# A change to a kernel

A Trainium2 kernel in raw Bass. Each change is traced through the code before it is run; then its result is given, and at the end why.

## The inputs

From the reference program:

~~~python
D_MODEL = 1024
BATCH = 1
SEQ = 256
DEPTH = 2
N_MIXERS = 2
SB_HEADS = 16
SB_HEAD_DIM = D_MODEL // SB_HEADS
Q_BLOCK = 128
RET_HEADS = 8
RET_QK_DIM = D_MODEL // RET_HEADS
RET_V_DIM = 2 * RET_QK_DIM
RET_CHUNK = 128
ROPE_BASE = 10000.0
N_EXPERTS = 16
N_GROUPS = 4
EXPERTS_PER_GROUP = N_EXPERTS // N_GROUPS
TOP_K = 2
D_EXPERT = D_MODEL // 2
N_SB = (DEPTH + 1) // 2
N_RET = DEPTH // 2
DEEPNORM_ALPHA = (2 * DEPTH) ** 0.25
DEEPNORM_BETA = (8 * DEPTH) ** -0.25
LN_EPS = 1e-5
DEPTH_2 = 1
SSM_WIDTH = D_MODEL // 2
SSM_GROUP = 16
SSM_GROUPS = SSM_WIDTH // SSM_GROUP
SSM_STATE = 64
DT_MIN = 1e-3
DT_MAX = 1e-1
ATTN_HEADS = 8
ATTN_KV_HEADS = 2
HEAD_DIM = 64
ATTN_WIDTH = ATTN_HEADS * HEAD_DIM
IDX_HEADS = 8
IDX_DIM = 32
TOPK_MAX = 256
ROPE_THETA = 10000.0
NEG_BIG = -1e30
PEER_HEADS = 8
PEER_KEYS = 128
PEER_EXPERTS = PEER_KEYS * PEER_KEYS
PEER_KEY_DIM = 128
PEER_TOPK = 16
PEER_CHUNK = 128
NORM_EPS = 1e-6
IN_WIDTH = sum(IN_SPLITS)
_drawn_inputs = setup_inputs
def setup_inputs(seed=0):
    out = dict(first_inputs(seed))
    for name, value in second_inputs(seed + 1).items():
        if name != "x":
            out[name + "_2"] = value
    return out
def setup_inputs(seed=0):
    import zlib
    import numpy as np
    out = dict(_drawn_inputs(seed))
    spreads = {}
    factors = {'ret_gn_g': 2.8,
     'a_re_2': 200.0,
     'norm_f_g_2': 22.945,
     'a_im_2': 30.376,
     'log_dt_2': 30.824,
     'b_re_2': 37.92,
     'b_im_2': 37.152,
     'c_re_2': 35.232,
     'c_im_2': 38.168}
    for name, (base, spread) in spreads.items():
        noise = np.random.default_rng([zlib.crc32(name.encode()), seed]).standard_normal(out[name].shape)
        drawn = base * np.exp(spread * noise) if base else spread * noise
        out[name] = __import__('jax').numpy.asarray(drawn.astype(out[name].dtype))
    for name, factor in factors.items():
        out[name] = (out[name] * factor).astype(out[name].dtype)
    return out
~~~

## The kernel

This version passes the check below. Parts that the changes do not touch are left out, as marked.

~~~python
from contextlib import ExitStack
import concourse.bass as bass
import numpy as np
from concourse import mybir
from concourse.alu_op_type import AluOpType as ALU
F32 = mybir.dt.float32
I32 = mybir.dt.int32
BF16 = mybir.dt.bfloat16
F32R = mybir.dt.float32r
U32 = mybir.dt.uint32
ACT = mybir.ActivationFunctionType
AX = mybir.AxisListType
P = 128
T = 256
TT = T // P
D = 1024
# ... lines 17 to 23 stand in the diff
RMS_EPS = 1e-6
SB_HEADS = 16
SB_DIM = D // SB_HEADS
RET_HEADS = 8
RET_V = 2 * D // RET_HEADS
EXPERTS = 16
GROUPS = 4
PER_GROUP = EXPERTS // GROUPS
# ... lines 32 to 40 left out
START = {}
# ... lines 42 to 45 left out
CHUNKS = _n
# ... lines 47 to 52 left out
class Core:
    def __init__(self, nc, ctx, inputs):
        self.nc = nc
        self.ctx = ctx
        self.A = inputs
        self.fetched = 0
        self.bank = ctx.enter_context(nc.psum_tensor("bank", [P, 8, 512], F32))
        self.consts = self.sb("consts", [P, 7, P])
        self.ident = self.consts[:, 0, :]
        self.tri_neg = self.consts[:, 1, :]
        self.ones_neg = self.consts[:, 2, :]
# ... lines 64 to 70 left out
        self.landed = [nc.alloc_semaphore(f"landed{s}") for s in range(RING)]
        self.chunk_used = nc.alloc_semaphore("chunk_used")
# ... lines 73 to 75 left out
    def sb(self, name, shape, dt=F32):
        return self.ctx.enter_context(self.nc.sbuf_tensor(name, shape, dt))
# ... lines 78 to 87 left out
    def step(self, ins):
        self.n += 1
        ins.then_inc(self.sem, 1)
        return ins
    def settle(self):
        self.eng.wait_ge(self.sem, self.n)
    def do(self, ins):
        self.step(ins)
        self.settle()
def fetch_chunks(sp, K, upto):
    upto = min(upto, CHUNKS)
    for n in range(K.fetched, upto):
        if n >= RING:
            sp.wait_ge(K.chunk_used, n - RING + 1)
        size = SHORT.get(n, CHUNK)
        sp.dma_start(K.ring[:, n % RING, 0:size], K.A["stream"][n, :, 0:size]).then_inc(K.landed[n % RING], 16)
    K.fetched = max(K.fetched, upto)
def wait_chunk(pe, K, n):
    pe.wait_ge(K.landed[n % RING], 16 * (n // RING + 1))
def feature_product(pe, K, n, xT, bank0, slot=None, land=None):
    if n is not None:
        slot, land = n % RING, 16 * (n // RING + 1)
# ... lines 110 to 116 left out
def token_product(pe, K, n, xT, banks, cols=COLS, kt=KD, start=True, stop=True):
    wait_chunk(pe, K, n)
    w = K.ring[:, n % RING, 0:kt * cols].rearrange("p (k c) -> p k c", k=kt)
    for tt in range(TT):
# ... lines 121 to 124 left out
def load_stage(K, scope):
    nc = K.nc
    K.ring = scope.enter_context(nc.sbuf_tensor("ring", [P, RING, CHUNK], F32))
    K.silu_c = scope.enter_context(nc.sbuf_tensor("silu_c", [P, KD], F32))
    K.c_wide = scope.enter_context(nc.sbuf_tensor("c_wide", [P, KD, P], F32))
# ... lines 130 to 132 left out
        def _(sp):
            sp.dma_start(K.silu_c[:], K.A["c_cols"]).then_inc(c_in, 16)
            fetch_chunks(sp, K, RING)
        @block.scalar
        def _(act):
            act.dma_start(K.consts[:], K.A["consts"]).then_inc(K.loaded, 16)
            act.dma_start(K.x[:], K.A["x_tokens"]).then_inc(K.loaded, 16)
            act.wait_ge(c_in, 16)
            act.activation(K.silu_c[:], K.silu_c[:], ACT.Silu).then_inc(act_done, 1)
        @block.vector
        def _(dve):
            dve.wait_ge(act_done, 1)
            dve.tensor_copy(K.c_wide[:], K.silu_c[:].unsqueeze(2).to_broadcast([P, KD, P])).then_inc(wide_done, 1)
            dve.wait_ge(wide_done, 1)
class AdaLN:
    def __init__(self, K, name):
        self.K, self.name, self.row = K, name, ADA_ROW[name]
        self.bias_in, self.h_ready, self.turned, self.evac = (
            K.sem(f"{name}_{s}") for s in ("bias_in", "h", "turned", "evac"))
# ... lines 152 to 157 left out
        K, n0 = self.K, START[self.name]
# ... lines 159 to 169 left out
        K, n0 = self.K, START[self.name]
# ... lines 171 to 176 left out
        for tt in range(TT):
# ... lines 178 to 185 left out
        def _(sp):
            fetch_chunks(sp, K, next_start(name) + RING)
        @block.scalar
        def _(act):
            ada.bias(act, slice(0, 3 * D))
            evacuate_turned(act, K, ada.turned, ada.evac)
        @block.tensor
        def _(pe):
            ada.tensor(pe)
        @block.vector
        def _(dve):
            ada.vector(dve, Chain(dve, K.sem(f"{name}_dve")), 1)
    ada.h_scope.close()
def turn_tokens(pe, K, h, h_ready, turned):
    for tt in range(TT):
# ... lines 201 to 210 left out
def layer_norm_stage(K, name, row, project, following=None):
# ... lines 212 to 216 left out
        sb = lambda n, s: stage.enter_context(nc.sbuf_tensor(f"{name}_{n}", s, F32))
# ... lines 218 to 222 left out
        def _(sp):
            sp.dma_start(g_row[:], K.A["ln_g"][row:row + 1, :].to_broadcast([P, D])).then_inc(rows_in, 16)
            sp.dma_start(b_row[:], K.A["ln_b"][row:row + 1, :].to_broadcast([P, D])).then_inc(rows_in, 16)
            if ada:
                fetch_chunks(sp, K, next_start(following) + RING)
        @block.tensor
        def _(pe):
            if project is not None:
                project(pe)
            if ada:
                ada.tensor(pe, y_read)
# ... lines 234 to 272 left out
def stick_breaking_stage(K):
    nc = K.nc
    n0 = START["sb_in"]
    W = T + P
    act_done, dve_done, q_zeroed, zeroed = (K.sem(f"sb_{s}") for s in ("act_done", "dve_done", "q_zeroed", "v_zeroed"))
    with ExitStack() as stage:
        sb = lambda n, s: stage.enter_context(nc.sbuf_tensor(f"sb_{n}", s, F32))
        oT = sb("oT", [P, KD, T])
        heads = stage.enter_context(ExitStack())
        sb = lambda n, s: heads.enter_context(nc.sbuf_tensor(f"sb_{n}", s, F32))
# ... lines 283 to 285 left out
        with nc.Block() as block:
            @block.sync
            def _(sp):
                fetch_chunks(sp, K, START["sb_out"] + RING)
            @block.gpsimd
            def _(pool):
                pool.memset(vz[:], 0.0).then_inc(zeroed, 1)
# ... lines 293 to 303 left out
            def empty(eng, i, done):
# ... lines 305 to 309 left out
                for j in range(6):
# ... lines 311 to 318 left out
                    for half in range(2):
                        lo = half * SB_DIM
# ... lines 321 to 330 left out
            def _(act):
                empty(act, 0, act_done)
            @block.vector
            def _(dve):
                dve.memset(qz[:], 0.0).then_inc(q_zeroed, 1)
                empty(dve, 1, dve_done)
# ... lines 337 to 432 left out
def moe_stage(K, layer, ada, following=None):
    nc = K.nc
    h = ada.h
    name = f"moe{layer}"
    n0, n_end = START[name], next_start(name)
    s_ = lambda s: K.sem(f"{name}_{s}")
    small_in, logits_made, exp_ready, exp_made, group_ready, ranks_made, weights_ready, flag_ready = (
        s_(s) for s in ("small_in", "logits", "exp_ready", "exp_made", "group", "ranks", "weights", "flag"))
    silu_done, prod_done, hidden_done, chain, spread, copied = (
# ... lines 442 to 455 stand in the diff
        pairs = sb("pairs", [P, TT * GROUPS, 6])
        col = sb("col", [P, 9, TT])
        grp = sb("grp", [P, 4, TT, GROUPS])
        group = sb("group", [P, TT, GROUPS])
        rank_in = sb("rank_in", [P, TT, GROUPS])
        order = sb("order", [P, GROUPS])
        flag = sb("flag", [P, 1], I32)
        top = sb("top", [P, TT, 8])
        top_i = sb("top_i", [P, TT, 8], U32)
        top_f = sb("top_f", [P, TT, 8])
        pick = sb("pick", [P, 2, EXPERTS])
        comb = sb("comb", [P, TT, P])
# ... lines 468 to 474 stand in the diff
                                   router_b[:].unsqueeze(1).to_broadcast([P, TT, EXPERTS]), ALU.add))
            c.do(dve.tensor_reduce(col[:, 0, :], lg[:], AX.X, ALU.max))
            dve.tensor_tensor(pr[:], lg[:], bc(col[:, 0, :], EXPERTS), ALU.subtract).then_inc(exp_ready, 1)
            dve.wait_ge(exp_made, 1)
            c.do(dve.tensor_reduce(col[:, 1, :], ex[:], AX.X, ALU.add))
# ... lines 480 to 491 left out
            dve.tensor_tensor(group[:], grp[:, 2, :, :], bc(col[:, 3, :], GROUPS), ALU.is_equal).then_inc(group_ready, 1)
# ... lines 493 to 520 left out
        def combine(dve, c):
            for tt in range(TT):
                for m in range(2):
                    c.step(dve.tensor_scalar(pick[:, m, :], K.iota[:, 0:EXPERTS], top_f[:, tt, m:m + 1],
                                             col[:, 6 + m, tt:tt + 1], ALU.is_equal, ALU.mult))
# ... lines 526 to 674 stand in the diff
            def down(slot, land, e_parity, start, stop):
                pe.wait_ge(K.landed[slot], land)
                w = K.ring[:, slot, :].rearrange("p (k c) -> p k c", k=4)
                for tt in range(TT):
                    for k in range(4):
                        for dh in range(2):
# ... lines 681 to 683 left out
                last.then_inc(K.chunk_used, 1)
            pe.wait_ge(weights_ready, 1)
            for tt in range(TT):
                last = pe.transpose(K.bank[:, 1, tt * P:(tt + 1) * P], comb[:, tt, :], K.ident)
            last.then_inc(made, 1)
            pe.wait_ge(wide_ready, 1)
            for n in range(EXPERTS // 2):
                if n >= 4:
                    pe.wait_ge(copied, n - 3)
# ... lines 693 to 696 left out
            pe.wait_ge(silu_done, 2)
            feature_product(pe, K, n0 + 2, K.hT, 4)
            pe.wait_ge(prod_done, 2)
            feature_product(pe, K, n0 + 3, K.hT, 6)
            pe.wait_ge(hidden_done, 1)
            pe.wait_ge(copied, 8)
            down((n0 + 4) % RING, 16 * ((n0 + 4) // RING + 1), 0, True, False)
            with pe.Fori(0, LOOPS) as i:
# ... lines 705 to 711 stand in the diff
                    feature_product(pe, K, None, K.hT, 6, slot[1], land[1])
                    pe.wait_ge(hidden_done, 2 * i + (2 + r))
                    down(slot[2], land[2], 1 - r, False, False)
            pe.wait_ge(hidden_done, EXPERTS)
            down((n_end - 1) % RING, 16 * ((n_end - 1) // RING + 1), 1, False, True)
        def scalar_dense(act):
            def silu_gate(e, gate_chunks):
                act.wait_ge(K.chunk_used, gate_chunks)
                for j in range(2):
                    if not (isinstance(e, int) and e == 0):
                        act.wait_ge(prod_done, 2 * e - 1 + j)
                    act.activation(gated[:, j, :], K.bank[:, 4 + j, :], ACT.Silu).then_inc(silu_done, 1)
            for n in range(EXPERTS // 2):
                act.wait_ge(spread, n + 1)
                act.activation(w_all[:, 2 * n:2 * n + 2, :], K.bank[:, n % 4, :].rearrange("p (e t) -> p e t", e=2),
                               ACT.Copy, scale=-1.0).then_inc(copied, 1)
# ... lines 728 to 732 left out
        def vector_dense(dve, c):
            def make_hidden(e, parity, up_chunks):
# ... lines 735 to 745 left out
                dve.tensor_tensor(hid[:, parity, :, :], prod[:], w.unsqueeze(1).to_broadcast([P, 4, T]),
                                  ALU.mult).then_inc(hidden_done, 1)
            combine(dve, c)
            dve.wait_ge(made, 1)
            dve.tensor_tensor(diag[:], K.bank[:, 1, 0:T].unsqueeze(1).to_broadcast([P, EXPERTS, T]),
                              K.ident[:, 0:EXPERTS].unsqueeze(2).to_broadcast([P, EXPERTS, T]),
                              ALU.mult).then_inc(wide_ready, 1)
# ... lines 753 to 757 left out
        with nc.Block() as block:
            @block.sync
            def _(sp):
                sp.dma_start(router[:], K.A["router_w"]).then_inc(small_in, 16)
                sp.dma_start(router_b[:], K.A["router_b"].to_broadcast([P, EXPERTS])).then_inc(small_in, 16)
                LOOPS = (n_end - n0 - RING) // RING
                assert K.fetched == n0 + RING and (n_end - n0) % RING == 0
# ... lines 765 to 772 stand in the diff
            def _(pe):
                pe.wait_ge(small_in, 32)
                for tt in range(TT):
                    for k in range(KD):
                        last = pe.matmul(K.bank[:, 0, tt * EXPERTS:(tt + 1) * EXPERTS], K.hT[:, k, tt * P:(tt + 1) * P],
# ... lines 778 to 784 left out
                pe.matmul(K.bank[:, 3, 0:GROUPS], K.ones_neg, group[:, 1, :], start=False, stop=True).then_inc(ranks_made, 1)
# ... lines 786 to 822 left out
def retention_stage(K):
    nc = K.nc
    n0 = START["ret_in"]
    s_ = lambda s: K.sem(f"ret_{s}")
# ... lines 827 to 829 left out
    var_ready, std_ready, out_ready, turned, oT_ready, gate_ready = (
        s_(s) for s in ("var", "std", "out", "turned", "oT", "gate"))
    with ExitStack() as stage:
        sb = lambda n, s, dt=F32: stage.enter_context(nc.sbuf_tensor(f"ret_{n}", s, dt))
        qkT = sb("qkT", [P, 2 * KD, T])
        heads = stage.enter_context(ExitStack())
        sb = lambda n, s, dt=F32: heads.enter_context(nc.sbuf_tensor(f"ret_{n}", s, dt))
# ... lines 837 to 845 left out
        with nc.Block() as block:
# ... lines 847 to 849 left out
            def _(sp):
                sp.dma_start(pos, K.A["positions"].to_broadcast([P, T])).then_inc(pos_in, 16)
                sp.dma_start(freq[:], K.A["inv_freq"]).then_inc(pos_in, 16)
                sp.dma_start(decay[:], K.A["decay"]).then_inc(small_in, 16)
                sp.dma_start(o[:, 1, :], K.A["ret_gn_g"].to_broadcast([P, 2 * D])).then_inc(gn_in, 16)
                fetch_chunks(sp, K, START["ret_out"] + RING)
# ... lines 856 to 874 left out
            def source(j, i):
# ... lines 876 to 892 left out
            def _(dve):
# ... lines 894 to 907 left out
                for j in range(12):
# ... lines 909 to 916 left out
                    else:
                        dve.wait_ge(act_done, j + 1)
                        dve.wait_ge(gn_in, 16)
                        cols = slice((j - 8) * 512, (j - 7) * 512)
# ... lines 921 to 949 left out
            def _(act):
                for h in range(RET_HEADS):
                    act.wait_ge(o_made, h + 1)
                    act.activation(o[:, :, h * RET_V:(h + 1) * RET_V], obank(h).rearrange("p (t e) -> p t e", t=TT),
                                   ACT.Copy).then_inc(o_copied, 1)
                act.wait_ge(var_ready, 1)
                act.activation(std[:], mv[:, :, :, 1], ACT.Sqrt, bias=eps[:]).then_inc(std_ready, 1)
# ... lines 957 to 1000 left out
            def _(act):
                for b in range(0, 8, 2):
                    act.wait_ge(turned, b + 1)
                    act.activation(qkT[:, 2 * b:2 * b + 2, :], K.bank[:, b, :].rearrange("p (k t) -> p k t", k=2), ACT.Copy)
            @block.vector
            def _(dve):
                for b in range(1, 8, 2):
                    dve.wait_ge(turned, b + 1)
                    dve.tensor_copy(qkT[:, 2 * b:2 * b + 2, :], K.bank[:, b, :].rearrange("p (k t) -> p k t", k=2))
# ... lines 1010 to 1016 left out
def rms_norm_turn_stage(K, name, gain, before=None, keep=None, out=None):
    nc = K.nc
    row_in, chain, ss_ready, std_ready, h_ready, turned, evac = (
        K.sem(f"{name}_{s}") for s in ("row_in", "dve", "ss", "std", "h", "turned", "evac"))
    with ExitStack() as stage, nc.Block() as block:
        sb = lambda n, s: stage.enter_context(nc.sbuf_tensor(f"{name}_{n}", s, F32))
# ... lines 1023 to 1025 left out
        def _(sp):
            sp.dma_start(g_row[:], K.A[gain].to_broadcast([P, D])).then_inc(row_in, 16)
            if out is not None:
                sp.wait_ge(h_ready, TT)
                sp.dma_start(out, h[:]).then_inc(K.stored, 16)
                sp.wait_ge(K.stored, 16)
# ... lines 1032 to 1042 left out
            def _(pe):
                turn_tokens(pe, K, h, h_ready, turned)
# ... lines 1045 to 1060 left out
def projection_and_s5_stage(K, S):
    nc = K.nc
    n0 = START["in2"]
    act_done, dve_done, swapped, rotated, rope_in, zeroed, chain, gates_done, pool_chain = (
        K.sem(f"in2_{s}") for s in ("act_done", "dve_done", "swapped", "rotated", "rope_in", "zeroed", "dve", "gates", "pool"))
    s_ = lambda s: K.sem(f"s5_{s}")
    small_in, trig_ready, trig_done, b_ready, turned, b_copied = (
        s_(s) for s in ("small_in", "trig_ready", "trig_done", "b_ready", "turned", "b_copied"))
    bu_made, w_used, s_ready, y_made, y_taken, tab_ready, tab_done = (
        s_(s) for s in ("bu_made", "w_used", "s_ready", "y_made", "y_taken", "tab_ready", "tab_done"))
    NT = S5_TILES
    with ExitStack() as stage, nc.Block() as block:
# ... lines 1073 to 1075 left out
        sb = lambda n, s: stage.enter_context(nc.sbuf_tensor(f"s5_{n}", s, F32))
# ... lines 1077 to 1267 left out
        def take(dve, c, n):
            dve.wait_ge(y_made, 4 * n + 4)
            dve.scalar_tensor_tensor(y[:, n, :], S.uT[:, n, :], d_skip[:, n:n + 1], K.bank[:, 4 + n % 2, 0:T],
                                     ALU.mult, ALU.add).then_inc(y_taken, 1)
        def s5_vector_start(dve, c):
            C = lambda i: col[:, i, :]
# ... lines 1274 to 1350 left out
        def _(pe):
            project_tensor(pe)
            s5_tensor(pe)
        @block.scalar
        def _(act):
            s5_scalar_start(act)
            project_scalar(act)
            s5_scalar(act)
        @block.vector
        def _(dve):
            c = Chain(dve, chain)
            s5_vector_start(dve, c)
            project_vector(dve, c)
            s5_vector(dve, c)
SEL = 64
TAKEN = -3e38
def sparse_attention_stage(K, S):
    nc = K.nc
    s_ = lambda s: K.sem(f"dsa_{s}")
    idx_made, relu_done, score_ready, score_masked, pick_ready, pick_masked, chain = (
        s_(s) for s in ("idx_made", "relu", "score", "score_masked", "pick", "pick_masked", "dve"))
    l_made, l_used, max_ready, exp_done, p_ready, turned, pT_ready, o_made, o_copied = (
        s_(s) for s in ("l_made", "l_used", "max", "exp", "p", "turned", "pT", "o_made", "o_copied"))
    with ExitStack() as stage, nc.Block() as block:
        sb = lambda n, s, dt=F32: stage.enter_context(nc.sbuf_tensor(f"dsa_{n}", s, dt))
# ... lines 1376 to 1471 left out
        def _(dve):
# ... lines 1473 to 1523 left out
            def take(n):
                tt, j = units[n]
                dve.wait_ge(o_made, n + 1)
                dve.tensor_copy(S.yaT[:, j, tt * P:(tt + 1) * P], K.bank[:, 4 + n % 2, 0:P]).then_inc(o_copied, 1)
# ... lines 1528 to 1534 left out
def join_stage(K, S):
    nc = K.nc
    s_ = lambda s: K.sem(f"join_{s}")
    gelu_done, sig_done, y_ready, chain, m_ready, turned, evac = (
        s_(s) for s in ("gelu", "sig", "y", "dve", "m", "turned", "evac"))
    with ExitStack() as stage, nc.Block() as block:
# ... lines 1541 to 1543 left out
        def _(sp):
            fetch_chunks(sp, K, next_start("w_out2") + RING)
        @block.scalar
        def _(act):
            act.activation(S.yT[:], S.yT[:], ACT.Gelu_apprx_tanh).then_inc(gelu_done, 1)
            act.wait_ge(K.chunk_used, n_glu + 1)
            act.activation(sig[:], K.bank[:, 0:2, :].rearrange("p b (c t) -> p (b c) t", c=2), ACT.Sigmoid).then_inc(sig_done, 1)
            evacuate_turned(act, K, turned, evac)
# ... lines 1552 to 1576 left out
        def _(dve):
# ... lines 1578 to 1581 left out
            product = lambda b: K.bank[:, b:b + 4, :].rearrange("p (t b) c -> p t (b c)", t=TT)
# ... lines 1583 to 1594 left out
        sb = lambda n, s: scope.enter_context(nc.sbuf_tensor(n, s, F32))
# ... lines 1596 to 1605 left out
PK_HEADS = 8
PK = 128
TOP = 16
U_SLOTS = 4
V_SLOTS = 3
def peer_query_stage(K, scores):
    nc = K.nc
    n_wq, n_keys = START["peer_wq"], START["peer_keys"]
# ... lines 1614 to 1619 stand in the diff
                feature_product(pe, K, n_wq + j, K.hT, 2 * j)
            wait_chunk(pe, K, n_keys)
            keys = K.ring[:, n_keys % RING, 0:2048].rearrange("p (m n) -> p m n", n=PK)
            for n in range(8):
                tt, g = n // 4, n % 4
                for done in (act_done, dve_done):
                    done_to = max(g, n // 2) + 1
                    pe.wait_ge(done, done_to)
# ... lines 1628 to 1634 left out
        def _(act):
            for j in range(4):
                act.wait_ge(K.chunk_used, n_wq + j + 1)
                act.activation(qT[:, 4 * j:4 * j + 2, :], tiles(2 * j), ACT.Copy).then_inc(act_done, 1)
            for n in range(0, 8, 2):
                act.wait_ge(s_made, n + 1)
                act.activation(scores[:, n // 4, n % 4 * 512:(n % 4 + 1) * 512], K.bank[:, n, :], ACT.Copy)
        @block.vector
        def _(dve):
            for j in range(4):
                dve.wait_ge(K.chunk_used, n_wq + j + 1)
                dve.tensor_copy(qT[:, 4 * j + 2:4 * j + 4, :], tiles(2 * j + 1)).then_inc(dve_done, 1)
            for n in range(1, 8, 2):
                dve.wait_ge(s_made, n + 1)
                dve.tensor_copy(scores[:, n // 4, n % 4 * 512:(n % 4 + 1) * 512], K.bank[:, n, :])
# ... lines 1650 to 1655 left out
def peer_stage(K, scores, scores_scope):
    nc = K.nc
    s_ = lambda s: K.sem(f"peer_{s}")
# ... lines 1659 to 1661 left out
        s_(s) for s in ("u_used", "gelu", "dve", "sel", "exp_ready", "exp_done"))
    with ExitStack() as stage:
# ... lines 1664 to 1666 left out
        sb = lambda n, s, dt=F32: route.enter_context(nc.sbuf_tensor(f"peer_{n}", s, dt))
# ... lines 1668 to 1676 left out
        hot = sb("hot", [P, TOP, TOP])
        col = sb("col", [P, 2, PK_HEADS])
        with nc.Block() as block:
            @block.sync
            def _(sp):
                for i in range(U_SLOTS):
                    sp.dma_start(u[:, i, :, :], K.A["peer_u"][i]).then_inc(u_in[i], 16)
                with sp.Fori(0, PK // U_SLOTS - 1) as g:
                    for i in range(U_SLOTS):
                        sp.wait_ge(u_used, g * U_SLOTS + (i + 1))
                        sp.dma_start(u[:, i, :, :], K.A["peer_u"][g * U_SLOTS + (U_SLOTS + i)]).then_inc(u_in[i], 16)
# ... lines 1688 to 1715 left out
            def _(dve):
                c = Chain(dve, chain)
                wide = lambda a: a.unsqueeze(2).to_broadcast([P, PK_HEADS, TOP])
# ... lines 1719 to 1754 left out
        sb = lambda n, s, dt=F32: hots.enter_context(nc.sbuf_tensor(f"peer_{n}", s, dt))
        selT = sb("selT", [P, 2, T])
        QT = 4
# ... lines 1758 to 1761 left out
        turned, selT_done, hot_ready, g_made, g_used = (s_(s) for s in ("turned", "selT", "hot", "g_made", "g_used"))
        neg_ready, away_made, b_ready = (s_(s) for s in ("neg", "away", "b_ready"))
        with nc.Block() as block:
            @block.sync
            def _(sp):
                for i in range(V_SLOTS):
                    sp.dma_start(v[:, i, :], K.A["peer_v"][i]).then_inc(v_in[i], 16)
# ... lines 1769 to 1784 left out
            def _(act):
# ... lines 1786 to 1788 left out
                def one_hot(b, first, count, used=None):
                    for q in range(QT):
                        at = bass.ds(first + q, 1) if used is not None else slice(first + q, first + q + 1)
# ... lines 1792 to 1832 left out
        BUFS = 3
        hi_ready, lo_ready, used = (s_(s) for s in ("hi", "lo", "used"))
        split = lambda n, shape: stage.enter_context(nc.sbuf_tensor(f"peer_{n}", [P, BUFS] + shape, F32R))
# ... lines 1836 to 1875 left out
            def _(act):
                def high(n, i, land):
                    act.wait_ge(v_in[i], land)
                    act.wait_ge(used, n + 1)
                    act.activation(h_hi[:, i % BUFS, :], h_tile(n), ACT.Copy)
                    act.activation(v_hi[:, i % BUFS, :], v[:, i, :], ACT.Copy).then_inc(hi_ready, 1)
                tiles(act, high)
            @block.vector
            def _(dve):
                def low(n, i, land):
                    dve.wait_ge(v_in[i], land)
                    dve.wait_ge(hi_ready, n + 1)
                    b = i % BUFS
                    dve.tensor_tensor(h_lo[:, b, :], h_tile(n), h_hi[:, b, :].bitcast(F32), ALU.subtract)
                    dve.tensor_tensor(v_lo[:, b, :], v[:, i, :], v_hi[:, b, :].bitcast(F32), ALU.subtract).then_inc(lo_ready, 1)
# ... lines 1891 to 1893 left out
        K = Core(nc, ctx, inputs)
# ... lines 1895 to 1917 left out
    rows, cols = w.shape
# ... lines 1919 to 1922 left out
    rows, cols = w.shape
# ... lines 1924 to 1950 left out
    before = np.exp((n + 1.0 + P - 1.0 - m) * lg)
# ... lines 1952 to 1959 left out
    stream = []
# ... lines 1961 to 1973 left out
    stream = np.concatenate(stream)
# ... lines 1975 to 2025 left out
~~~

## The check

Each version is built for the chip and then run in the instruction-level simulator with its race detector on. The run must end, and the outputs must be finite and agree with the reference within bounds. A version can fail by a data race, a semaphore race, a deadlock, NaN or inf, wrong values, a read of memory that it has not written, or a refusal by the build. The simulator fills memory that was never written with NaN and refuses most reads of bytes that still belong to an earlier tile. The race detector takes semaphore waits and drains, with what follows from them, as order. Queue order serves between TensorE's matmuls and transposes, except in the row-tile case below; on another engine it does not order a compute instruction's write after an earlier compute instruction's read, whatever the distance. It also counts as data races, when nothing orders them, two engines on one PSUM bank and 32-partition quadrant, reads included; two matmuls from different row tiles of one tiling mode into one bank and quadrant; and two Pool instructions in which different Q7 cores both read or both write the same 16 partitions, the cores being counted from each operand's start partition. A wait on an engine's compute instruction covers its earlier compute instructions. Most reads of SBUF or PSUM bytes last written under another tensor's name are refused, padding included.

## Change 1, to the kernel above

~~~diff
--- before.py
+++ after.py
@@ -17,7 +17,7 @@
 KD = D // P
 CHUNK = 4096
 COLS = CHUNK // KD
-RING = 6
+RING = 3
 DEPTH = 2
 ALPHA = float((2 * DEPTH) ** 0.25)
 LN_EPS = 1e-5
@@ -442,14 +442,18 @@
         s_(s) for s in ("silu", "prod", "hidden", "dve", "spread", "copied"))
     with ExitStack() as stage:
         sb = lambda n, s, dt=F32: stage.enter_context(nc.sbuf_tensor(f"{name}_{n}", s, dt))
-        tokens = sb("tokens", [P, EXPERTS * T])
-        wide = sb("wide", [P, EXPERTS * T])
-        weights = sb("slot_w", [P, EXPERTS, P])
-        hid = sb("hid", [P, 2, 4, T])
+        w_room = sb("w_room", [P, EXPERTS * T])
+        room = sb("room", [P, EXPERTS * T])
         hot = sb("hot", [P, TT, GROUPS, P])
         hotT = sb("hotT", [P, GROUPS, T])
         eq = sb("eq", [P, TT, P])
-        zero = sb("zero", [P, COLS], BF16)
+        gated_s, hidden_s = sb("gated_s", [P, COLS]), sb("hidden_s", [P, COLS])
+        slot_w = sb("slot_w", [P, EXPERTS])
+        Q = 4
+        split = lambda n, shape: stage.enter_context(nc.sbuf_tensor(f"{name}_{n}", [P] + shape, F32R))
+        w_hi, w_lo = split("w_hi", [Q, CHUNK // Q]), split("w_lo", [Q, CHUNK // Q])
+        slots_hi, slots_lo = split("slots_hi", [KD * P]), split("slots_lo", [KD * P])
+        hid_hi, hid_lo = split("hid_hi", [4 * P]), split("hid_lo", [4 * P])
         router = sb("router", [P, KD, EXPERTS])
         router_b = sb("router_b", [P, EXPERTS])
         lg, pr, ex = (sb(n, [P, TT, EXPERTS]) for n in ("lg", "pr", "ex"))
@@ -468,7 +472,6 @@
         def route(dve, c):
             bc = lambda a, n: a.unsqueeze(2).to_broadcast([P, TT, n])
             c.step(dve.memset(comb[:], 0.0))
-            c.step(dve.memset(zero[:], 0.0))
             c.step(dve.tensor_scalar(order[:], K.iota[:, 0:GROUPS], -1.0, float(GROUPS), ALU.mult, ALU.add))
             dve.wait_ge(logits_made, 1)
             c.do(dve.tensor_tensor(lg[:], K.bank[:, 0, 0:TT * EXPERTS].rearrange("p (t e) -> p t e", t=TT),
@@ -526,149 +529,210 @@
                 c.settle()
                 c.do(dve.tensor_tensor(comb[:, tt, 0:EXPERTS], pick[:, 0, :], pick[:, 1, :], ALU.add))
             dve.sem_inc(weights_ready, 1)
-        made, scattered, hot_ready, wide_ready, taken = (s_(s) for s in ("made", "scattered", "hot_ready", "wide", "taken"))
-        slots = tokens[:].rearrange("p (k g s) -> p k g s", k=KD, g=GROUPS)
-        slot_comb = wide[:].rearrange("p (t e s) -> p t e s", t=TT, e=EXPERTS)
-        y_g, hotT_g = wide[:, 0:D], wide[:, D:D + T]
-        gated_s, prod_s = hid[:, 1, 0:2, :].rearrange("p a b -> p (a b)"), hid[:, 1, 2:4, :].rearrange("p a b -> p (a b)")
-        hid_s = hid[:, 0, :, :].rearrange("p (a b) (c s) -> p a (b c) s", a=2, s=P)
-        FIRST = 14
-        def place(i, r, m):
-            c = n0 + max(3 * r - 1, 0) + m if i is None else n0 + 3 * (PER_GROUP + r) - 1 + m
-            land = 16 * (c // RING + 1)
-            return c % RING, land if i is None else 3 * PER_GROUP // RING * 16 * i + land
-        def expert(i, r):
+        made, spread_w, hot_ready, wide_ready, gathered, slots_h, slots_l = (
+            s_(s) for s in ("made", "spread_w", "hot_ready", "wide", "gathered", "slots_h", "slots_l"))
+        hi_done, lo_done, q_used, turned, hid_h, hid_l, taken = (
+            s_(s) for s in ("hi", "lo", "q_used", "turned", "hid_h", "hid_l", "taken"))
+        y_all = w_room[:].rearrange("p (g d) -> p g d", g=GROUPS)
+        LAST_DOWN = n_end - 1 - n0
+        def number(i, r):
             return r if i is None else PER_GROUP * i + (PER_GROUP + r)
+        def chunk(i, r, m):
+            if i is None:
+                return max(3 * r - 1, 0) + m, 0
+            return 3 * (PER_GROUP + r) - 1 + m, 3 * PER_GROUP * i
         def tensor_gathered(pe):
-            pe.sem_inc(scattered, 1)
+            pe.sem_inc(q_used, Q)
             pe.wait_ge(hot_ready, TT)
+            def gather(i):
+                for k in range(KD):
+                    for tt in range(TT):
+                        if i is None:
+                            one = hot[:, tt, 0, :]
+                        else:
+                            one = hot[:, tt, bass.ds(i + 1, 1), :].rearrange("p o s -> p (o s)")
+                        last = pe.matmul(K.bank[:, 2 + k // 4, k % 4 * P:(k % 4 + 1) * P], h[:, tt, k * P:(k + 1) * P],
+                                         one, start=(tt == 0), stop=(tt == 1))
+                last.then_inc(gathered, 1)
+            gather(None)
             for g in range(GROUPS):
                 for tt in range(TT):
-                    last = pe.transpose(K.bank[:, g // 2, (g % 2) * T + tt * P:(g % 2) * T + (tt + 1) * P],
+                    last = pe.transpose(K.bank[:, 4 + g // 2, (g % 2) * T + tt * P:(g % 2) * T + (tt + 1) * P],
                                         hot[:, tt, g, :], K.ident)
-                if g % 2:
-                    last.then_inc(made, 1)
-            for k in range(KD):
-                if k >= 6:
-                    pe.wait_ge(copied, k - 5)
+            last.then_inc(made, 1)
+            pe.wait_ge(weights_ready, 1)
+            for g in range(GROUPS):
+                mine = slice(g * PER_GROUP, (g + 1) * PER_GROUP)
                 for tt in range(TT):
-                    last = pe.matmul(K.bank[:, (2 + k) % 8, :], h[:, tt, k * P:(k + 1) * P],
-                                     hot[:, tt, :, :].rearrange("p g s -> p (g s)"), start=(tt == 0), stop=(tt == 1))
-                last.then_inc(made, 1)
-            for n in range(4):
-                pe.wait_ge(copied, 3 + n)
-                for tt in range(TT):
-                    pe.wait_ge(wide_ready, tt + 1)
-                    last = pe.matmul(K.bank[:, 2 + n, :], K.ones_neg, slot_comb[:, tt, 4 * n:4 * n + 4, :],
-                                     start=(tt == 0), stop=(tt == 1))
-                last.then_inc(made, 1)
-            pe.wait_ge(copied, FIRST)
-            for b in range(4):
-                pe.matmul(K.bank[:, b, :], zero[:, 0:P], zero[:], start=True, stop=False)
+                    last = pe.matmul(K.bank[:, 6, mine], hot[:, tt, g, :], comb[:, tt, mine], start=(tt == 0), stop=(tt == 1))
+            last.then_inc(spread_w, 1)
+            def quarters(c, product):
+                for q in range(Q):
+                    pe.wait_ge(lo_done, Q * c[1] + (Q * c[0] + q + 1))
+                    product(q, w_hi[:, q, :], w_lo[:, q, :]).then_inc(q_used, 1)
             def up_product(i, r, m):
-                slot, land = place(i, r, m)
-                pe.wait_ge(K.landed[slot], land)
-                w = K.ring[:, slot, :].rearrange("p (k c) -> p k c", k=KD)
-                for c in range(4):
-                    for k in range(KD):
-                        x = slots[:, k, 0, :] if i is None else slots[:, k, bass.ds(i + 1, 1), :].rearrange("p o s -> p (o s)")
-                        last = pe.matmul(K.bank[:, 4 + m, c * P:(c + 1) * P], w[:, k, c * P:(c + 1) * P], x,
-                                         start=(k == 0), stop=(k == KD - 1))
-                last.then_inc(K.chunk_used, 1)
-            def down_product(slot, land, r):
-                pe.wait_ge(K.landed[slot], land)
-                w = K.ring[:, slot, :].rearrange("p (k c) -> p k c", k=4)
+                def product(q, high, low):
+                    for k in (2 * q, 2 * q + 1):
+                        x_high, x_low = slots_hi[:, k * P:(k + 1) * P], slots_lo[:, k * P:(k + 1) * P]
+                        cols = slice(k % 2 * COLS, (k % 2 + 1) * COLS)
+                        pe.matmul(K.bank[:, m, :], x_high, high[:, cols], start=(k == 0), stop=False)
+                        pe.matmul(K.bank[:, m, :], x_high, low[:, cols], start=False, stop=False)
+                        last = pe.matmul(K.bank[:, m, :], x_low, high[:, cols], start=False, stop=(k == KD - 1))
+                    return last
+                quarters(chunk(i, r, m), product)
+            def turn_hidden(e):
+                pe.wait_ge(hidden_done, e)
                 for k in range(4):
-                    for dh in range(2):
-                        last = pe.matmul(K.bank[:, 6 + dh, :], hid_s[:, r % 2, k, :], w[:, k, dh * 512:(dh + 1) * 512],
-                                         start=(r == 0 and k == 0), stop=(r == PER_GROUP - 1 and k == 3))
-                last.then_inc(K.chunk_used, 1)
-            def scatter(count, stop):
-                pe.wait_ge(taken, count)
-                for tt in range(TT):
-                    for dh in range(2):
-                        last = pe.matmul(K.bank[:, 2 * tt + dh, :], hotT_g[:, tt * P:(tt + 1) * P],
-                                         y_g[:, dh * 512:(dh + 1) * 512], start=False, stop=stop)
-                last.then_inc(scattered, 1)
+                    last = pe.transpose(K.bank[:, 4, k * P:(k + 1) * P], hidden_s[:, k * P:(k + 1) * P], K.ident)
+                last.then_inc(turned, 1)
+            def down_product(c, e, r):
+                def product(q, high, low):
+                    x_high, x_low = hid_hi[:, q * P:(q + 1) * P], hid_lo[:, q * P:(q + 1) * P]
+                    for x, w, first, final in ((x_high, high, True, False), (x_high, low, False, False), (x_low, high, False, True)):
+                        for dh in range(2):
+                            last = pe.matmul(K.bank[:, 6 + dh, :], x, w[:, dh * 512:(dh + 1) * 512],
+                                             start=(first and r == 0 and q == 0),
+                                             stop=(final and r == PER_GROUP - 1 and q == Q - 1))
+                    return last
+                pe.wait_ge(hid_l, e)
+                quarters(c, product)
             def experts(i):
                 for r in range(PER_GROUP):
-                    first = i is None and r == 0
-                    e = expert(i, r)
-                    if not first:
+                    e = number(i, r)
+                    if r == 0 and i is not None:
+                        gather(i)
+                        down_product(chunk(i, -1, 2), PER_GROUP * i + (PER_GROUP - 1), 2)
+                    if r == 0:
+                        pe.wait_ge(slots_l, 1 if i is None else i + 2)
+                    if i is not None or r:
                         pe.wait_ge(silu_done, e)
                     up_product(i, r, 0)
-                    if not first:
-                        pe.wait_ge(prod_done, e)
+                    if i is not None or r:
+                        turn_hidden(e)
                     up_product(i, r, 1)
-                    if i is not None and r == 1:
-                        scatter(i + 1, False)
-                    if not first:
-                        pe.wait_ge(hidden_done, e)
-                        down_product(*place(i, r, 2), (r - 1) % PER_GROUP)
+                    if r < PER_GROUP - 1 and (i is not None or r):
+                        if r == 1 and i is not None:
+                            pe.wait_ge(taken, i + 1)
+                        down_product(chunk(i, r, 2), e, (r - 1) % PER_GROUP)
             experts(None)
             with pe.Fori(0, GROUPS - 1) as i:
                 experts(i)
-            pe.wait_ge(hidden_done, EXPERTS)
-            down_product((n_end - 1) % RING, 16 * ((n_end - 1) // RING + 1), PER_GROUP - 1)
-            scatter(GROUPS, True)
+            down_product((LAST_DOWN - 1, 0), EXPERTS - 1, PER_GROUP - 2)
+            turn_hidden(EXPERTS)
+            down_product((LAST_DOWN, 0), EXPERTS, PER_GROUP - 1)
+            pe.wait_ge(taken, GROUPS)
+            for tt in range(TT):
+                for dh in range(2):
+                    for g in range(GROUPS):
+                        pe.matmul(K.bank[:, 2 * tt + dh, :], hotT[:, g, tt * P:(tt + 1) * P],
+                                  y_all[:, g, dh * 512:(dh + 1) * 512], start=(g == 0), stop=(g == GROUPS - 1))
         def scalar_gathered(act):
-            outs = [hotT[:, 0:2, :], hotT[:, 2:4, :]] + [slots[:, k, :, :] for k in range(KD)]
-            for n, out in enumerate(outs):
-                act.wait_ge(made, n + 1)
-                act.activation(out, K.bank[:, n % 8, :].rearrange("p (a b) -> p a b", a=out.shape[1]), ACT.Copy).then_inc(copied, 1)
-            for n in range(4):
-                act.wait_ge(made, len(outs) + n + 1)
-                act.activation(weights[:, 4 * n:4 * n + 4, :], K.bank[:, 2 + n, :].rearrange("p (e s) -> p e s", e=4),
-                               ACT.Copy, scale=-1.0).then_inc(copied, 1)
-            def take(g, used):
-                act.wait_ge(K.chunk_used, used)
-                act.wait_ge(scattered, g + 1)
-                source = hotT[:, g, :] if isinstance(g, int) else hotT[:, bass.ds(g, 1), :].rearrange("p o t -> p (o t)")
-                act.activation(hotT_g, source, ACT.Copy)
-                act.activation(y_g, K.bank[:, 6:8, :].rearrange("p b c -> p (b c)"), ACT.Copy).then_inc(taken, 1)
+            def high(c, after=None):
+                at = n0 + c[0]
+                for q in range(Q):
+                    if q == 0:
+                        act.wait_ge(K.landed[at % RING], 16 * (at // RING + 1) if isinstance(c[1], int) else
+                                    16 * (3 * PER_GROUP // RING) * c[2] + 16 * (at // RING + 1))
+                    act.wait_ge(q_used, Q * c[1] + (Q * c[0] + q + 1))
+                    act.activation(w_hi[:, q, :], K.ring[:, at % RING, q * CHUNK // Q:(q + 1) * CHUNK // Q],
+                                   ACT.Copy).then_inc(hi_done, 1)
+                    if after and q in after:
+                        after[q]()
+            def of(i, r, m):
+                return chunk(i, r, m) + (i,)
+            def slots_high(i):
+                act.wait_ge(gathered, 1 if i is None else i + 2)
+                act.activation(slots_hi[:], K.bank[:, 2:4, :].rearrange("p b c -> p (b c)"), ACT.Copy).then_inc(slots_h, 1)
+            def hidden_high(e):
+                act.wait_ge(turned, e)
+                act.activation(hid_hi[:], K.bank[:, 4, :], ACT.Copy).then_inc(hid_h, 1)
+            def silu_gate(i, r, e):
+                c = chunk(i, r, 0)
+                act.wait_ge(q_used, Q * c[1] + (Q * c[0] + 2 * Q))
+                if i is not None or r:
+                    act.wait_ge(hidden_done, e)
+                act.activation(gated_s[:], K.bank[:, 0, :], ACT.Silu).then_inc(silu_done, 1)
+            def take(g, done):
+                act.wait_ge(q_used, done)
+                out = y_all[:, g, :] if isinstance(g, int) else y_all[:, bass.ds(g, 1), :].rearrange("p o d -> p (o d)")
+                act.activation(out, K.bank[:, 6:8, :].rearrange("p b c -> p (b c)"), ACT.Copy).then_inc(taken, 1)
+            slots_high(None)
+            act.wait_ge(made, 1)
+            act.activation(hotT[:].rearrange("p g t -> p (g t)"), K.bank[:, 4:6, :].rearrange("p b c -> p (b c)"), ACT.Copy).then_inc(copied, 1)
             def experts(i):
                 for r in range(PER_GROUP):
-                    first = i is None and r == 0
-                    e = expert(i, r)
-                    act.wait_ge(K.chunk_used, n0 + 1 if first else 3 * e + n0)
-                    if not first:
-                        act.wait_ge(prod_done, e)
-                    act.activation(gated_s, K.bank[:, 4, :], ACT.Silu).then_inc(silu_done, 1)
-                    if i is not None and r == 0:
-                        take(i, 3 * PER_GROUP * i + (n0 + 3 * PER_GROUP + 2))
+                    e = number(i, r)
+                    if r == 0 and i is not None:
+                        high(of(i, -1, 2), {1: lambda: slots_high(i)})
+                    if r == 1 and i is not None:
+                        high(of(i, r, 0), {1: lambda: take(i, Q * 3 * PER_GROUP * i + Q * (3 * PER_GROUP + 3))})
+                    else:
+                        high(of(i, r, 0))
+                    after = {2: lambda: silu_gate(i, r, e)}
+                    if i is not None or r:
+                        after[1] = lambda: hidden_high(e)
+                    high(of(i, r, 1), after)
+                    if r < PER_GROUP - 1 and (i is not None or r):
+                        high(of(i, r, 2))
             experts(None)
             with act.Fori(0, GROUPS - 1) as i:
                 experts(i)
-            take(GROUPS - 1, n_end)
-        def vector_gathered(dve, c):
+            high((LAST_DOWN - 1, 0, None))
+            high((LAST_DOWN, 0, None), {1: lambda: hidden_high(EXPERTS)})
+            take(GROUPS - 1, Q * (LAST_DOWN + 2))
+        def vector_gathered(dve, c_):
             for tt in range(TT):
                 dve.tensor_tensor(hot[:, tt, :, :], eq[:, tt, :].unsqueeze(1).to_broadcast([P, GROUPS, P]),
                                   group[:, tt, :].unsqueeze(2).to_broadcast([P, GROUPS, P]), ALU.mult).then_inc(hot_ready, 1)
-            combine(dve, c)
-            for tt in range(TT):
-                dve.tensor_tensor(slot_comb[:, tt, :, :], eq[:, tt, :].unsqueeze(1).to_broadcast([P, EXPERTS, P]),
-                                  comb[:, tt, 0:EXPERTS].unsqueeze(2).to_broadcast([P, EXPERTS, P]), ALU.mult).then_inc(wide_ready, 1)
+            combine(dve, c_)
+            def low(c, after=None):
+                at = n0 + c[0]
+                for q in range(Q):
+                    dve.wait_ge(hi_done, Q * c[1] + (Q * c[0] + q + 1))
+                    dve.tensor_tensor(w_lo[:, q, :], K.ring[:, at % RING, q * CHUNK // Q:(q + 1) * CHUNK // Q],
+                                      w_hi[:, q, :].bitcast(F32), ALU.subtract).then_inc(lo_done, 1)
+                    if after and q in after:
+                        after[q]()
+                dve.wait_ge(lo_done, Q * c[1] + (Q * c[0] + Q))
+                dve.sem_inc(K.chunk_used, 1)
+            def slots_low(i):
+                dve.wait_ge(slots_h, 1 if i is None else i + 2)
+                dve.tensor_tensor(slots_lo[:], K.bank[:, 2:4, :].rearrange("p b c -> p (b c)"), slots_hi[:].bitcast(F32),
+                                  ALU.subtract).then_inc(slots_l, 1)
+            def hidden_low(e):
+                dve.wait_ge(hid_h, e)
+                dve.tensor_tensor(hid_lo[:], K.bank[:, 4, :], hid_hi[:].bitcast(F32), ALU.subtract).then_inc(hid_l, 1)
+            def make_hidden(i, r, e, c=None):
+                c = c or chunk(i, r, 1)
+                dve.wait_ge(q_used, Q * c[1] + (Q * c[0] + 2 * Q))
+                dve.wait_ge(silu_done, e + 1)
+                if i is not None or r:
+                    dve.wait_ge(turned, e)
+                w = slot_w[:, e:e + 1] if isinstance(e, int) else slot_w[:, bass.ds(e, 1)]
+                dve.scalar_tensor_tensor(hidden_s[:], K.bank[:, 1, :], w, gated_s[:], ALU.mult, ALU.mult).then_inc(hidden_done, 1)
+            slots_low(None)
+            dve.wait_ge(spread_w, 1)
+            c_.do(dve.tensor_copy(slot_w[:], K.bank[:, 6, 0:EXPERTS]))
             def experts(i):
                 for r in range(PER_GROUP):
-                    first = i is None and r == 0
-                    e = expert(i, r)
-                    dve.wait_ge(K.chunk_used, n0 + 2 if first else 3 * e + (n0 + 1))
-                    dve.wait_ge(silu_done, e + 1)
-                    if not first:
-                        dve.wait_ge(hidden_done, e)
-                    dve.tensor_tensor(prod_s, gated_s, K.bank[:, 5, :], ALU.mult).then_inc(prod_done, 1)
-                    dve.wait_ge(prod_done, e + 1)
-                    if first:
-                        dve.wait_ge(copied, FIRST)
-                    w = weights[:, e, :] if i is None else weights[:, bass.ds(e, 1), :].rearrange("p o s -> p (o s)")
-                    dve.tensor_tensor(hid_s[:, r % 2, :, :], prod_s.rearrange("p (c s) -> p c s", c=4),
-                                      w.unsqueeze(1).to_broadcast([P, 4, P]), ALU.mult).then_inc(hidden_done, 1)
+                    e = number(i, r)
+                    if r == 0 and i is not None:
+                        low(chunk(i, -1, 2), {1: lambda: slots_low(i), 2: lambda: make_hidden(i, -1, PER_GROUP * i + (PER_GROUP - 1))})
+                    if r == 1 and i is None:
+                        low(chunk(i, r, 0), {1: lambda: make_hidden(None, 0, 0)})
+                    else:
+                        low(chunk(i, r, 0))
+                    low(chunk(i, r, 1), {1: lambda: hidden_low(e)} if i is not None or r else None)
+                    if r < PER_GROUP - 1 and (i is not None or r):
+                        low(chunk(i, r, 2), {1: lambda: make_hidden(i, r, e)})
             experts(None)
             with dve.Fori(0, GROUPS - 1) as i:
                 experts(i)
-        w_all = tokens[:].rearrange("p (e t) -> p e t", e=EXPERTS)
-        diag = wide[:].rearrange("p (e t) -> p e t", e=EXPERTS)
-        room = weights[:].rearrange("p e s -> p (e s)")
+            low((LAST_DOWN - 1, 0), {1: lambda: make_hidden(None, PER_GROUP - 1, EXPERTS - 1, (LAST_DOWN - 2, 0))})
+            low((LAST_DOWN, 0), {1: lambda: hidden_low(EXPERTS)})
+        w_all = w_room[:].rearrange("p (e t) -> p e t", e=EXPERTS)
+        diag = room[:].rearrange("p (e t) -> p e t", e=EXPERTS)
+        hid = room[:, 2048:4096].rearrange("p (b k t) -> p b k t", b=2, k=4)
         gated, prod = room[:, 0:1024].rearrange("p (j c) -> p j c", j=2), room[:, 1024:2048].rearrange("p (c t) -> p c t", c=4)
         LOOPS = (EXPERTS - 2) // 2
         def tensor_dense(pe):
@@ -705,7 +769,7 @@
                 for r in range(2):
                     c = n0 + 5 + 3 * r
                     slot = [(c + m) % RING for m in range(3)]
-                    land = [16 * i + 16 * ((c + m) // RING + 1) for m in range(3)]
+                    land = [16 * (6 // RING) * i + 16 * ((c + m) // RING + 1) for m in range(3)]
                     pe.wait_ge(silu_done, 4 * i + (4 + 2 * r))
                     feature_product(pe, K, None, K.hT, 4, slot[0], land[0])
                     pe.wait_ge(prod_done, 4 * i + (4 + 2 * r))
@@ -765,8 +829,8 @@
                 with sp.Fori(0, LOOPS) as i:
                     for j in range(RING):
                         slot = (n0 + j) % RING
-                        sp.wait_ge(K.chunk_used, 6 * i + (n0 + j + 1))
-                        sp.dma_start(K.ring[:, slot, :], K.A["stream"][6 * i + (n0 + RING + j)]).then_inc(K.landed[slot], 16)
+                        sp.wait_ge(K.chunk_used, RING * i + (n0 + j + 1))
+                        sp.dma_start(K.ring[:, slot, :], K.A["stream"][RING * i + (n0 + RING + j)]).then_inc(K.landed[slot], 16)
                 K.fetched = n_end
                 fetch_chunks(sp, K, n_end + RING)
             @block.tensor
@@ -1614,6 +1678,9 @@
     act_done, dve_done, s_made = (K.sem(f"peerq_{s}") for s in ("act_done", "dve_done", "s_made"))
     with ExitStack() as stage, nc.Block() as block:
         qT = stage.enter_context(nc.sbuf_tensor("peer_qT", [P, 2 * PK_HEADS, T], F32))
+        @block.sync
+        def _(sp):
+            fetch_chunks(sp, K, CHUNKS)
         @block.tensor
         def _(pe):
             for j in range(4):
~~~

### Trace

1. Hunks in order.
 - `RING` 6→3: ring tensor, `landed` list, every slot and land formula.
 - MoE buffers: `tokens`, `wide`, `weights`, `hid`, `zero` go. `w_room`, `room`, `gated_s`, `hidden_s`, `slot_w` and the F32R pairs `w_*`, `slots_*`, `hid_*` come.
 - `route`: the `zero` memset goes.
 - Gathered path rewritten on PE, ACT and DVE: banks 0/1 up, 2/3 gather, 4/5 transposes, 6/7 down. `chunk_used` now comes from DVE.
 - Dense views: `diag`, `hid`, `gated`, `prod` all lie in `room`.
 - Dense `land` and the sync loop take `RING`. `peer_query_stage` gains a fetch.

2. Space per partition. The ring falls from 96 to 48 KiB. MoE loses `weights` 8, `hid` 8 and `zero` 1 KiB, and gains 4 (gated/hidden) + 32 (`w_*`) + 8 (`slots_*`) + 4 (`hid_*`) KiB and 64 bytes. The net is about 17 KiB less, so space is no fault.

3. Do the sync loops match three slots? `LOOPS = (48-3)//3 = 15`. Trip 0 waits for `chunk_used` n0+1, n0+2, n0+3 and loads n0+3..n0+5. Trip 14 loads n0+45..n0+47. Slot `(n0+j)%3` equals the slot of n0+3+3i+j. Dense takes 6 chunks a trip, two rounds per slot, and `16*(6//RING)*i` is 32i. These agree.

4. Which stages relied on the six-deep prefetch? Join fetches to `next_start("w_out2") + RING`, now three chunks of the peer queries, while four plus the keys are needed. The added `fetch_chunks(sp, K, CHUNKS)` supplies the rest: chunk wq+3 waits for `chunk_used` wq+1, which the first product gives. Stick breaking, retention, AdaLN, layer norm and join have their own fetches. The sync code of `projection_and_s5_stage` is left out, so whether it fetches its later chunks cannot be read.

5. Chunk order in the gathered path. `chunk(None,r,m)`: r=0 gives 0,1; r=1 gives 2,3,4; r=2 gives 5,6,7; r=3 gives 8,9. For i=0 `chunk(i,-1,2)` is 10, then 11,12,13; r=1 14,15,16; r=2 17,18,19; r=3 20,21. Trip 1 begins at 22, trip 2 ends at 45, then 46 and 47. PE, ACT and DVE all walk this order.

6. Quarter buffers. `pe.sem_inc(q_used, Q)` makes 4. ACT writes quarter q of chunk c at `q_used >= 4c+q+1`, exactly when chunk c-1's quarter q is consumed. DVE follows `hi_done`, PE follows `lo_done`, so neither `w_hi` nor `w_lo` is overwritten while PE or DVE reads it. The landed wait for trip i adds `16*4*i`, twelve chunks over three slots. DVE waits for `lo_done` 4c+4 before `sem_inc(K.chunk_used, 1)`; ACT's read of the ring lies behind `hi_done`. The ring slot is therefore free when refilled.

7. Can the first trips deadlock? ACT copies chunk 1 quarters 0..2, then `silu_gate` waits for `q_used` 8: chunk 0 whole, which DVE's `low` of chunk 0 permits. Next, DVE's `low` of chunk 2 calls `make_hidden(None,0,0)` after quarter 1, waiting for `q_used` 12 (chunk 1 whole) and `silu_done` 1; both come. PE does chunk 2, `turn_hidden(1)`, chunk 3. ACT in chunk 3 calls `hidden_high(1)` after quarter 1, when `turned` is 1, then `silu_gate` for expert 1 at `q_used` 16. DVE calls `hidden_low(1)`. Chunk 4 needs `hid_l` 1. No cycle forms.

8. Trip i=0. ACT in chunk 10 calls `slots_high(0)` after quarter 1, waiting for `gathered` 2; PE gathers right after chunk 9, which depends on nothing later. DVE calls `slots_low(0)`, then `make_hidden(i,-1,3)` at `q_used` 4*9+8=44, `silu_done` 4, `turned` 3. PE does down chunk 10 with `hid_l` 3, waits for `slots_l` 2, does 11, then `turn_hidden(4)` at `hidden_done` 4. In chunk 14 `take` waits for 60 = 4+4*14: chunk 13 is complete. PE waits for `taken` 1 before down 16 restarts banks 6/7.

9. The end. `low((46,0))` makes hidden 15 at `q_used` 188 = 4+4*46, which is chunk 45 consumed, with `turned` 15. `turn_hidden(16)` follows down 46; ACT's `hidden_high(16)` lies in chunk 47 after quarter 1; the last `take` waits for 4*49 = 196 = 4+4*48. The tail ends.

10. PSUM conflicts.
 - Bank 0: PE waits for `silu_done` e.
 - Bank 1: PE waits for `hidden_done` e inside `turn_hidden`.
 - Banks 2/3: rewritten only after PE's earlier `slots_l` wait; ACT reads first, DVE after `slots_h`.
 - Bank 4: rewritten after the previous `hid_l`. For the first turn, the `hotT` copy precedes `silu_done` 1 on ACT, and `hidden_done` 1 follows from that.
 - Bank 6: `slot_w` is copied on DVE before `hid_l` 1.
 - Final scatter to 0..3: behind `taken` 4 and `hidden_done` 16.

 Start flags: the Trainium skill's PSUM page says a `first_mm` clears the written-bits of a whole bank by quadrants. In `gather` four groups share a bank, but each closes (`tt` 0,1) before the next opens. Banks 6 and 7 start once each at r=0, q=0, so the partial sums survive.

11. SBUF hazards. `slots_hi` is rewritten after `gathered`, behind PE's last up product. `hid_hi` is rewritten after `turned` e, behind down e-1. `hidden_s` waits for `turned`, `gated_s` for `hidden_done`, and these also order each engine's own rewrites. All bytes of `w_room` read through `y_all` come from four `take`s. Nothing reads unwritten bytes here.

12. Values. `slots` is [feature, slot], so bank m holds [slot, column], scaled by `slot_w[:, e]` per partition; the sign is positive without `ones_neg`. Three F32R products keep the low parts. Transposed hidden meets quarter q, 1024 columns, as k=q. `hotT` [slot, token] scatters to bank 2*tt+dh as before.

13. Dense aliasing: does `gated` overwrite `diag` while PE reads it? ACT waits for `spread` through 8 in the printed copy loop; the printed waits then chain `prod` behind `silu_done` and `hid` behind `prod`. `hid` is 2048 columns, 2*4*256.

14. Operands. Each DVE instruction has at most one PSUM tensor input, within the rule on the skill's PSUM page. F32R outputs follow the same split form as the peer stage. `slot_w[:, bass.ds(e, 1)]` is a register-held pointer scalar; the Trainium skill does not say more about it.

15. Weighing: no printed line fails. The riskiest new access is DVE's release of ring slots and the reuse of `w_hi`, closed by `dve.wait_ge(lo_done, ...)` and `act.wait_ge(q_used, ...)`. The residual doubts are a hidden stage that leaned on six prefetched chunks, which would deadlock, and the number of semaphores, whose allocation is left out. The forecast is a pass.

Verdict before the run: it passes the check (chance of passing: 75 in 100).

### Result

The version passed the check.

## Why change 1 passed

A near version deadlocked:

~~~text
DeadlockException: Deadlock detected!
simulate(): machine quiescent with 50 timeline(s) still parked — deadlock:
  core 0 I-9573: parked on SemWait { wait: SyncWait { sync_type: semaphore, id: 101, ant_name: Some("landed1"), wait_mode: sem_ge_imm, wait_value: Some(864), wait_reg: None }, receive_overhead_ns: 29 }
  core 0 I-9663: parked on SemWait { wait: SyncWait { sync_type: semaphore, id: 103, ant_name: Some("chunk_used"), wait_mode: sem_ge_imm, wait_value: Some(161), wait_reg: None }, receive_overhead_ns: 8 }
[cut]
~~~

From that version to this one:

~~~diff
--- before.py
+++ after.py
@@ -1679,4 +1679,7 @@
     with ExitStack() as stage, nc.Block() as block:
         qT = stage.enter_context(nc.sbuf_tensor("peer_qT", [P, 2 * PK_HEADS, T], F32))
+        @block.sync
+        def _(sp):
+            fetch_chunks(sp, K, CHUNKS)
         @block.tensor
         def _(pe):
~~~

The easiest place to break was the chunk prefetch outside the MoE rewrite. Join ends with `fetch_chunks(sp, K, next_start("w_out2") + RING)`. At `RING = 6` that covered the peer query's needs: four `n_wq` chunks and one keys chunk. At `RING = 3` it reaches only three chunks past that start. The rest come from the added `fetch_chunks(sp, K, CHUNKS)`, which waits for `chunk_used` at n_wq+1 before chunk n_wq+3 and, if the keys directly follow, at n_wq+2 before them.

The near version lacks just that block. Its message waits for `landed1` at 864 = 16·54, so n//3 = 53 and n%3 = 1: chunk 160. The other wait, `chunk_used` at 161, asks that chunk 160 be consumed. This fits `n_wq + j + 1` with j = 3 and n_wq = 157, if the peer queries directly follow `w_out2`: join's fetch then stops at 159. The two parked instructions are likely the tensor engine's fourth product and an evacuation behind it; the message does not name engines.

The deciding rule comes from the code: a `landed` wait is met only if some stage issues that chunk's DMA. In the MoE path, `lo_done` and `q_used` protect the ring slots and `w_hi` and `w_lo`, and their counts agree over all 48 chunks.

On a chip. No chip run of this version is shown, and a pass in the simulator leaves that open.

The trace in hindsight. The forecast was right. Step 4 decided it: it counted three prefetched chunks against five needed and closed the gap with the added fetch. The counts in steps 2, 3 and 5 to 9 recompute.

Step 13 is false in "the printed waits then chain `prod` behind `silu_done`": the body of `make_hidden` up to its last write is left out, so no wait before `prod`, and none between `prod` and `hid`, is printed.

Step 4 left open the sync code of `projection_and_s5_stage`, which is not printed. Step 15 named the DVE ring release as riskiest; the near run shows the peer fetch was the line that mattered. The pass settles, in the simulator, the doubts about another starved stage and the number of semaphores.

To carry over. When a prefetch ring is made shorter, compare, for each later stage, the chunks it waits for with those the earlier fetch now reaches, and find the line that issues the remainder.
